# A change to a kernel

A Trainium2 kernel in raw Bass. Each change is traced through the code before it is run; then its result is given, and at the end why.

## The inputs

From the reference program:

~~~python
D_MODEL = 1024
BATCH = 1
SEQ = 256
DEPTH = 2
HEAD_DIM = 64
ATTN_HEADS = 8
ATTN_WIDTH = ATTN_HEADS * HEAD_DIM
GLA_HEADS = 4
GLA_DK = 64
GLA_DV = 128
GLA_K_WIDTH = GLA_HEADS * GLA_DK
GLA_V_WIDTH = GLA_HEADS * GLA_DV
GLA_GATE_RANK = 16
GLA_TAU = 16.0
GLA_CHUNK = 64
MIX_WIDTH = ATTN_WIDTH + GLA_V_WIDTH
IN_WIDTH = 3 * ATTN_WIDTH + 2 * GLA_K_WIDTH + 2 * GLA_V_WIDTH + GLA_GATE_RANK
D_FF = -(-8 * D_MODEL // (3 * 256)) * 256
ROPE_THETA = 500000.0
ROPE_DIM = HEAD_DIM // 4
DILATED_PATTERNS = ((128, 1), (512, 4), (2048, 16))
N_PATTERNS = len(DILATED_PATTERNS)
N_KEYS = DILATED_PATTERNS[0][0] // DILATED_PATTERNS[0][1] + 1
Q_BLOCK = 128
RMS_EPS = 1e-6
F32 = jnp.float32
DEPTH_2 = 1
N_HEADS_FOX = 8
N_HEADS_MOBA = 8
FOX_WIDTH = N_HEADS_FOX * HEAD_DIM
MOBA_WIDTH = N_HEADS_MOBA * HEAD_DIM
MIX_WIDTH_2 = FOX_WIDTH + MOBA_WIDTH
IN_WIDTH_2 = 3 * FOX_WIDTH + 3 * MOBA_WIDTH + N_HEADS_FOX
MOBA_BLOCK = 256
MOBA_TOPK = 3
MOBA_Q_CHUNK = 64
TOP_K = 4
def setup_inputs(seed=0):
    out = dict(first_inputs(seed))
    for name, value in second_inputs(seed + 1).items():
        if name != "x":
            out[name + "_2"] = value
    return out
def setup_inputs(seed=0):
    import zlib
    import numpy as np
    out = dict(_drawn_inputs(seed))
    spreads = {}
    factors = {'b_ada_2': 4.525,
     'g_pre_mix_2': 6.004,
     'g_post_mix_2': 5.861,
     'b_forget_2': 8.0,
     'rel_bias_2': 3.91,
     'g_pre_ffn_2': 2.726,
     'g_post_ffn_2': 8.0,
     'b_router_2': 6.478,
     'b_gate_up_2': 8.0,
     'b_down_2': 52.876}
    for name, (base, spread) in spreads.items():
        noise = np.random.default_rng([zlib.crc32(name.encode()), seed]).standard_normal(out[name].shape)
        drawn = base * np.exp(spread * noise) if base else spread * noise
        out[name] = jnp.asarray(drawn.astype(out[name].dtype))
    for name, factor in factors.items():
        out[name] = (out[name] * factor).astype(out[name].dtype)
    return out
~~~

## The kernel

This version passes the check below. Parts that the changes do not touch are left out, as marked.

~~~python
from contextlib import ExitStack
import concourse.bass as bass
import numpy as np
from concourse import mybir
P = 128
S = 256
T = S // P
D = 1024
KD = D // P
L = 2
HD = 64
AH = 8
# ... lines 13 to 17 left out
F = 2816
FB = F // P
# ... lines 20 to 35 left out
BANK = 512
# ... lines 37 to 40 left out
GU_CHUNKS = FB // 2
DN_BLOCKS = 3
DN_CHUNKS = -(-FB // DN_BLOCKS)
CHUNKS = IN_CHUNKS + OUT_CHUNKS + GU_CHUNKS + DN_CHUNKS
USES = CHUNKS // DENSE_SLOTS
assert USES * DENSE_SLOTS == CHUNKS
ADA_W = 512
ADA_BUFFERS = 3
ADA_STEPS = 3 * D // ADA_W * KD
# ... lines 50 to 67 left out
def constants():
# ... lines 69 to 81 left out
    cos, sin = np.ones((HD, S)), np.zeros((HD, S))
# ... lines 83 to 104 left out
    bucket = np.where(d < exact, np.maximum(d, 0), np.minimum(far, BUCKETS - 1))
    c["bucket"][np.where(d >= 0, bucket, BUCKETS), np.arange(2 * S)] = np.where(d >= 0, -1, OFF)
    c["iota"][:] = np.arange(LISTED)
    part, e, never = i // NE, i % NE, 4.0 * S
    c["over"][:, 0] = np.where(part == 0, -1, np.where(e < FIRST, part * SLOTS, never))
    c["upto_full"][:, 0] = np.where((part == 0) & (e >= FIRST), SLOTS, never)
    c["over_full"][:, 0] = np.where(e < FIRST, never, np.maximum(part // 2 * 2, 1) * SLOTS)
    order = part // 2 * NE + e
    c["before_pair"][:] = order[:, None] < order[None, :]
    c["odd"][:, 0] = 2 * LEAD + part % 2
    c["expert"][:, 0] = e
    c["pairs"][:] = np.arange(MIXED) * 2
    return np.concatenate([c[k] for k in CONST], axis=1).astype(np.float32)
PER = dict(
    x_ready=2 * T, sq_post=2 * T, sq_pre=2 * T, rstd_post=2 * T, rstd_pre=2 * T, pre_ready=2 * T,
    sq_attn=1, sq_gla=1, rstd_attn=1, rstd_gla=1, mixed_ready=1, transposed_a=3, transposed_b=3,
    ht_act=6, ht_dve=6, gains_ready=1, post_gains=32, gate_weights=48,
    q_proj=1, q_raw=1, q_rot=1, q_ready=1, k_proj=1, k_raw=1, k_rot=1, k_ready=1,
    v_proj=1, v_ready=1, gqk_proj=1, gqk_ready=1, low_proj=1, low_ready=1, z_proj=1, z_step=3,
    decay_sum=1, gv_proj=1, gv_ready=1, gr_proj=1, gr_ready=1,
    scores=AH, logits=AH, probs=AH, probs_t=AH, probs_ready=AH, attended=AH, attn_out=1,
    gla_diff=LEVELS, gla_abs=LEVELS, gla_decay=LEVELS, gla_qe=LEVELS, gla_ke=LEVELS,
    gla_scores=LEVELS + 1, gla_merged=LEVELS + 1, gla_done=1, gla_square=1, zeros_set=1,
# ... lines 128 to 134 stand in the diff
    sel_ready=1, selected=1, gathered=2, xt_act=1, xt_dve=1, wt_t=1, wt_ready=1, gu_ready=2, gu_drained=2, clipped=2,
    sig_ready=2, gated=2, actv_ready=2, act_t=2, att_ready=2, dn_chunk=2, yp_act=1, yp_dve=1, combined=1,
)
DN_CREDIT = PERG["dn_chunk"]
GU_MIXED, GU_SAME = 8, 4
MIX_AT, MIX_TILE = (1, OUT_CHUNKS + 1), (OUT_CHUNKS, OUT_CHUNKS + 1)
DN_TAIL = DN_CHUNKS - 2
DN_AT, DN_TILE = [n + 1 + (n >= DN_TAIL) for n in range(DN_CHUNKS)], (DN_TAIL + 1, DN_CHUNKS + 1)
PRE_MIX, ATTN, GLA, POST_MIX, PRE_FFN, POST_FFN = range(6)
IN_ORDER_2 = (0, 1, 2, 3, 5, 4)
USED_2 = [("q_proj", L, 1), ("k_proj", L, 1), ("v_proj", L, 1), ("q_proj", L, 2), ("v_proj", L, 2)]
FREED_2 = [("k_proj", L, 2), ("k_proj", L, 2), ("k_proj", L, 2), ("attended", L, 2 * AH),
           ("mix_done", L, MIX_AT[0]), ("mix_done", L, MIX_AT[1])]
EXPERT_SLOT = [3, 4, 2, 5, 0, 1]
USED = ([(n, 1) for n in ("q_proj", "k_proj", "v_proj", "gqk_proj", "gv_proj", "gr_proj")]
        + [("mix_done", n) for n in MIX_AT] + [("gu_done", n + 1) for n in range(GU_CHUNKS)]
        + [("dn_done", PER["dn_done"] + n) for n in DN_AT])
GAINS = (("mix_pre_norm", 0, KD), ("attn_out_norm", KD, 4), ("gla_out_norm", KD + 4, 4), ("ffn_pre_norm", 2 * KD, KD))
def times(ap, axis, n):
    return ap.unsqueeze(axis).broadcast_to(tuple(ap.shape[:axis]) + (n,) + tuple(ap.shape[axis:]))
def program(nc, A, const, out):
    ctx = ExitStack()
    with ctx:
# ... lines 158 to 163 left out
        def pb(name):
            return ctx.enter_context(nc.psum_tensor(name, [P, 2, BANK], F32))
        X = sb("X", [P, T, D])
        XN = sb("XN", [P, T, D])
        HT = sb("HT", [P, KD, S])
        ring = sb("ring", [P, RING, SLOT])
        K = sb("K", [P, NCONST])
        arena = sb("arena", [P, FB * S])
        gla = sb("gla", [P, 7 * 1024])
        prob = sb("prob", [P, 4, 3 * P])
        POSTG = sb("POSTG", [P, 2, D])
# ... lines 175 to 180 left out
        ones = sb("ones", [P, P])
# ... lines 182 to 186 left out
        modc = sb("modc", [P, L, 2 * KD])
        PA, PB, PC, PD = (pb(n) for n in ("PA", "PB", "PC", "PD"))
# ... lines 189 to 207 left out
        ACTC, ACTF = (rounded(n, [P, FB, S]) for n in ("arena", "gla"))
        ring_r = rounded("ring", [P, RING, SLOT])
        SG = gl(FB * S, 2 * P * T).rearrange("p (t n) -> p t n", t=T)
        HID = gl(FB * S + 2 * P * T, 4 * P * T).rearrange("p (u t n) -> p u t n", u=2, t=T)
        ADAB = prob[:, :, :].rearrange("p a n -> p (a n)").rearrange("p (u n) -> p u n", u=ADA_BUFFERS)
        ASUM = ring[:, 5, 0:3 * D]
        JUNK = [gl(FB * S, D), prob[:, :, :].rearrange("p a n -> p (a n)")[:, 0:D]]
# ... lines 215 to 218 left out
        GATES = [r5(3 * D, D), r5(2 * D, D)]
# ... lines 220 to 224 left out
        ADAROWS = gl(0, 2 * D)
# ... lines 226 to 228 left out
        DIST = gla[0:AH, 2 * D:2 * D + 2 * S]
# ... lines 230 to 235 left out
        YP = ar(1024, D)
# ... lines 237 to 240 left out
        BZ = [gl(2 * D * n, 2 * D) for n in (0, 1)]
        XG, XL, SIG, ACTV = (gl(4 * D + BANK * n, BANK) for n in range(4))
        BD = prob[0:NE, 0:3, :].rearrange("p a n -> p (a n)")[:, 0:D]
# ... lines 244 to 251 left out
        rt = gl(4 * D, T * (5 * NE + 32 + P)).rearrange("p (t n) -> p t n", t=T)
# ... lines 253 to 262 left out
        S_ = {}
# ... lines 264 to 284 left out
        ones_set, half_set = (sem(n) for n in ("ones_set", "half_set"))
        stored = sem("stored")
        def upto(name, l, k):
            return S_[name], l * PER[name] + k
# ... lines 289 to 296 left out
        def split(k):
            i = IN_CHUNKS + OUT_CHUNKS + k
            width = SLOT if k < GU_CHUNKS else min(DN_BLOCKS, FB - DN_BLOCKS * (k - GU_CHUNKS)) * D
# ... lines 300 to 305 left out
        def of_head(blocks, r):
            return blocks[r * HD:(r + 1) * HD].rearrange("p (a r) s -> p a r s", r=2)[:, :, r, :]
        def attention(h):
            n = h % AH
            q, k, val, bias, pair = (QF, KF, VF, BIAS_F, PC) if h < AH else (QB, KB, VB, BIAS_B, PB)
            return q[:, n // 2, :], k[:, n, :], [x[:, n * HD:(n + 1) * HD] for x in val], bias[:, n, :], pair
        block = ctx.enter_context(nc.Block())
        def layer_chunk(l, i):
            w = lambda name: A[name][bass.ds(l, 1), :, :].rearrange("l (c p) n -> p (l c) n", p=P)
            if i < IN_CHUNKS + OUT_CHUNKS:
                name, n = ("w_in", i) if i < IN_CHUNKS else ("w_out", i - IN_CHUNKS)
                src, rows, width = w(name)[:, :, n * BANK:(n + 1) * BANK], KD, BANK
            elif i < IN_CHUNKS + OUT_CHUNKS + GU_CHUNKS:
# ... lines 319 to 321 left out
            else:
                n = DN_BLOCKS * (i - IN_CHUNKS - OUT_CHUNKS - GU_CHUNKS)
                rows, width = min(DN_BLOCKS, FB - n), D
                src = w("w_down")[:, n:n + rows, :]
                if rows == 1:
                    return [(src[:, :, h * BANK:(h + 1) * BANK], h * BANK, 1, BANK) for h in range(2)]
# ... lines 328 to 330 left out
        def _(sp):
# ... lines 332 to 342 left out
            for i in range(IN_CHUNKS + OUT_CHUNKS):
# ... lines 344 to 349 left out
                src = A[name][0].rearrange("(c p) n -> p c n", p=P)[:, :, n * BANK:(n + 1) * BANK]
                for h in range(2):
                    rows = slice(h * KD // 2, (h + 1) * KD // 2)
                    sp.dma_start(ring[:, s, :].rearrange("p (c n) -> p c n", n=BANK)[:, rows, :], src[:, rows, :]) \
                        .then_inc(wfull[s], 16)
            def load_gate_up(e, x, first, waits, bias_free):
                w = A["w_gate_up_2"][0, bass.ds(e, 1), :, :].rearrange("e (c p) n -> p (e c) n", p=P)
                for c in range(4):
                    load_slot(first + c, w[:, 2 * c:2 * c + 2, :], waits[c])
                    if c == 2:
                        sp.wait_ge(*bias_free)
                        sp.dma_start(BZ[x][0:1, :], A["b_gate_up_2"][0, bass.ds(e, 1), :]).then_inc(bfull[x], 16)
            def load_down(e, q, n, wait):
                w = A["w_down_2"][0, bass.ds(e, 1), :, :].rearrange("e (c p) n -> p (e c) n", p=P)
# ... lines 364 to 380 left out
            def expert(G, x):
                return sp.value_load(items[0:1, bass.ds(2 * G + x, 1)], min_val=0, max_val=NE - 1)
# ... lines 383 to 399 left out
            for t in range(T):
                sp.wait_ge(*upto("x_ready", L, T + t + 1))
                sp.dma_start(out[0, t * P:(t + 1) * P, :], X[:, t, :]).then_inc(stored, 16)
            sp.wait_ge(stored, 16 * T)
        @block.gpsimd
        def _(pool):
            steps = [0]
            def inverse_rms(l, ev, a, b, squares, ready):
                pool.wait_ge(*squares)
                nc.gpsimd.tensor_tensor(st(1, ev, a, b), st(0, ev, a, b), eps[:, a:b], ALU.add) \
                    .then_inc(S_["pool_step"], 1)
                steps[0] += 1
                pool.wait_ge(*upto("pool_step", l, steps[0]))
                nc.gpsimd.tensor_tensor(st(2, ev, a, b), st(1, ev, a, b), half[:, a:b], ALU.pow).then_inc(ready, 1)
            def norms(l, n, post, pre):
                for t in range(T):
                    inverse_rms(l, post, t, t + 1, upto("sq_post", l, T * n + t + 1), S_["rstd_post"])
                    if pre is not None:
                        inverse_rms(l, pre, t, t + 1, upto("sq_pre", l, T + T * n + t + 1), S_["rstd_pre"])
            nc.gpsimd.memset(eps[:, :], EPS)
            nc.gpsimd.memset(half[:, :], -0.5).then_inc(half_set, 1)
            nc.gpsimd.memset(ones[:, :], 1.0).then_inc(ones_set, 1)
            pool.wait_ge(half_set, 1)
            for t in range(T):
                inverse_rms(0, PRE_MIX, t, t + 1, upto("sq_pre", 0, t + 1), S_["rstd_pre"])
# ... lines 425 to 430 stand in the diff
                last.then_inc(S_["gains_ready"], 1)
                nc.gpsimd.memset(gl(0, 1024), 0.0)
                nc.gpsimd.memset(ar(3072, 2048), 0.0)
                nc.gpsimd.memset(ring[:, 5, 0:3072], 0.0).then_inc(S_["zeros_set"], 1)
                row = lambda name: A[name][bass.ds(l, 1), :]
                pool.dma_start(WLOW[:, :, :], A["w_in"][bass.ds(l, 1), :, IN_CHUNKS * BANK:]
                               .rearrange("l (c p) n -> p (l c) n", p=P)).then_inc(S_["gate_weights"], 16)
                pool.dma_start(WGU[:, :], A["gla_w_gate_up"][bass.ds(l, 1), :, :].rearrange("l r n -> (l r) n")) \
                    .then_inc(S_["gate_weights"], 16)
                pool.dma_start(BGATE[:, :], row("gla_b_gate").rearrange("l (a p) -> p (l a)", p=P),
                               allow_slow_non_contiguous=True) \
                    .then_inc(S_["gate_weights"], 16)
                pool.dma_start(POSTG[:, 0, :], row("mix_post_norm").broadcast_to((P, D))).then_inc(S_["post_gains"], 16)
                pool.dma_start(POSTG[:, 1, :], row("ffn_post_norm").broadcast_to((P, D))).then_inc(S_["post_gains"], 16)
                for n in range(LEVELS):
                    pool.wait_ge(*upto("gla_decay", l, n + 1))
                    if n >= 2:
                        pool.wait_ge(*upto("gla_scores", l, n))
                    for r in range(2):
                        last = nc.gpsimd.tensor_tensor(of_head(KE[:, n % 2], r), of_head(GKT, r),
                                                       EDEC[r * HD:(r + 1) * HD], ALU.mult)
                    last.then_inc(S_["gla_ke"], 1)
                inverse_rms(l, ATTN, 0, T, upto("sq_attn", l, 1), S_["rstd_attn"])
                inverse_rms(l, GLA, 0, T * GH, upto("sq_gla", l, 1), S_["rstd_gla"])
                norms(l, 0, POST_MIX, PRE_FFN)
                for s in range(ADA_STEPS):
                    j, kc = divmod(s, KD)
                    if s >= ADA_BUFFERS:
                        pool.wait_ge(*upto("ada_used", l, s - ADA_BUFFERS + 1))
                    pool.dma_start(ADAB[:, s % ADA_BUFFERS, :], A["w_ada_2"][0, kc * P:(kc + 1) * P,
                                                                   bass.ds(l * (3 * D) + j * ADA_W, ADA_W)]) \
# ... lines 462 to 465 left out
            for n in range(2):
                pool.dma_start(ADAROWS[:, n * D:(n + 1) * D], A["b_ada_2"][0:1, (3 * n + 2) * D:(3 * n + 3) * D]
                               .broadcast_to((P, D))).then_inc(ada_rows_loaded, 16)
            pool.dma_start(POSTG[:, 0, :], A["g_post_mix_2"].broadcast_to((P, D))).then_inc(gates_loaded, 16)
            pool.dma_start(POSTG[:, 1, :], A["g_post_ffn_2"].broadcast_to((P, D))).then_inc(gates_loaded, 16)
# ... lines 471 to 474 left out
            for t in range(T):
                pool.dma_start(FLIPPED[:, :, t * P:P + 2 * t * P],
                               bass.AP(tensor=dist_dram.tensor, offset=P - P * t, ap=[[1, P], [2 * S, AH], [1, (t + 1) * P]])) \
# ... lines 478 to 489 left out
        def _(act):
# ... lines 491 to 499 left out
            act.dma_start(WF[:, :, :], A["w_in_2"][0, :, IN_CHUNKS * BANK:].rearrange("(c p) n -> p c n", p=P)) \
# ... lines 501 to 509 left out
            def square(src, t, ev, done):
                A_(JUNK[t], src, ACT.Square, scale=D ** -0.5, accum_out=st(0, ev, t, t + 1)).then_inc(S_[done], 1)
            def norms(l, n, rows_ready, post, pre):
                for t in range(T):
                    act.wait_ge(*rows_ready[t])
                    square(banks((PC, PD)[t]), t, post, "sq_post")
                    if pre is not None:
                        act.wait_ge(*upto("x_ready", l, T * n + t + 1))
                        square(X[:, t, :], t, pre, "sq_pre")
            def fill_ht(l, n):
                for half in range(2):
# ... lines 521 to 525 left out
                    for b in range(2):
                        c, src = 4 * half + b, (PA, PB)[half][:, 0, b * S:(b + 1) * S]
                        if l is not L:
                            last = A_((HTC if n == 2 else HT)[:, c, :], src, ACT.Copy, scale=GC[:, n * KD + c:n * KD + c + 1])
                        elif n == 1:
                            last = A_(HT[:, c, :], src, ACT.Copy)
# ... lines 532 to 534 left out
            def coarse(l, k):
# ... lines 536 to 539 left out
                A_(to, w, ACT.Copy).then_inc(S_["w_coarse"], 1)
            def hidden_coarse(l, i):
                act.wait_ge(*upto("hidden_t", l, i + 1))
                A_(ACTC[:, 2 * i:2 * i + 2, :].rearrange("p f s -> p (f s)"), PB[:, i % 2, :], ACT.Copy) \
# ... lines 544 to 561 left out
            with act.Fori(0, L) as l:
                fill_ht(l, 0)
                act.wait_ge(*upto("q_proj", l, 1))
                A_(QRAW.rearrange("p b s -> p (b s)"), banks(PC), ACT.Copy).then_inc(S_["q_raw"], 1)
                act.wait_ge(*upto("k_proj", l, 1))
                A_(KRAW.rearrange("p b s -> p (b s)"), banks(PA), ACT.Copy).then_inc(S_["k_raw"], 1)
                act.wait_ge(*upto("v_proj", l, 1))
                for t in range(T):
                    last = A_(V[t], PC[:, t, :], ACT.Copy)
                last.then_inc(S_["v_ready"], 1)
                act.wait_ge(*upto("gqk_proj", l, 1))
                A_(GQ.rearrange("p a s -> p (a s)"), PD[:, 0, :], ACT.Copy, scale=SCALE)
                act.wait_ge(*upto("zeros_set", l, 1))
                for r in range(2):
                    last = A_(of_head(GKT, r), PD[r * HD:(r + 1) * HD, 1, :].rearrange("p (a s) -> p a s", s=S), ACT.Copy)
# ... lines 577 to 587 left out
                A_(GV, PB[:, :, :], ACT.Copy).then_inc(S_["gv_ready"], 1)
                act.wait_ge(*upto("gr_proj", l, 1))
                A_(GRS, PC[:, :, :], ACT.Silu).then_inc(S_["gr_ready"], 1)
                decay(l, 0)
                for h in range(AH):
# ... lines 593 to 598 left out
                        act.wait_ge(*upto("attended", l, h - 1))
                    A_(prob[:, 2 + h % 2, :], PA[:, h % 2, 0:3 * P], ACT.Copy).then_inc(S_["probs_ready"], 1)
                act.wait_ge(*upto("attn_out", l, 1))
                for t in range(T):
                    last = A_(ar(AW * t, AW), XN[:, t, 0:AW], ACT.Square, scale=AW ** -0.5, accum_out=st(0, ATTN, t, t + 1))
                last.then_inc(S_["sq_attn"], 1)
                act.wait_ge(*upto("gla_done", l, 1))
                A_(ar(1024, 1024), banks(PD), ACT.Square, scale=GDV ** -0.5).then_inc(S_["gla_square"], 1)
                fill_ht(l, 1)
                coarse(l, 0)
                norms(l, 0, [upto("mix_done", l, n) for n in MIX_TILE], POST_MIX, PRE_FFN)
                fill_ht(l, 2)
                coarse(l, 1)
                act.wait_ge(c_loaded, 16)
                A_(cc[:, 1, :], cc[:, 0, :], ACT.Silu).then_inc(S_["c_silu"], 1)
                for i in range(GU_CHUNKS):
                    act.wait_ge(*upto("gu_done", l, i + 1))
                    if i:
                        act.wait_ge(*upto("act_done", l, i))
                    A_(SG, (PD, PA)[i % 2][:, :, 0:S], ACT.Silu).then_inc(S_["silu_done"], 1)
                    if i:
                        hidden_coarse(l, i - 1)
                    coarse(l, i + 2)
# ... lines 622 to 630 stand in the diff
                    act.wait_ge(*upto("q_proj", L, n))
                    A_(q.rearrange("p b s -> p (b s)"), banks(pair), ACT.Copy, scale=-SCALE).then_inc(S_["q_ready"], 1)
                elif k is not None:
                    act.wait_ge(*upto("k_proj", L, n))
                    act.wait_ge(zeros, 1)
                    for r in range(2):
                        last = A_(of_head(k, r), banks(pair)[r * HD:(r + 1) * HD].rearrange("p (b s) -> p b s", s=S), ACT.Copy)
                    last.then_inc(S_["k_ready"], 1)
                else:
                    act.wait_ge(*upto("v_proj", L, n))
                    for t in range(T):
                        last = A_(val[t], pair[:, t, :], ACT.Copy)
                    last.then_inc(S_["v_ready"], 1)
            def take_flipped(n):
                act.wait_ge(flipped_done, n + 1)
                act.wait_ge(gates_biased, 1)
                A_(BIAS_B.rearrange("p h n -> p (h n)")[:, n * D:(n + 1) * D], banks(PD), ACT.Copy).then_inc(bias_b_ready, 1)
            take(PC, "q_proj", 1, QF, None, None, None)
            act.wait_ge(forget_in, 1)
            A_(LF[:, 1], LF[:, 0], ACT.Abs).then_inc(forget_step, 1)
            act.wait_ge(forget_step, 1)
            A_(LF[:, 1], LF[:, 1], ACT.Exp, scale=-1.0).then_inc(forget_step, 1)
            act.wait_ge(forget_step, 2)
            A_(LF[:, 1], LF[:, 1], ACT.Ln, bias=1.0).then_inc(forget_step, 1)
            act.wait_ge(dist_done, 1)
            A_(DIST, PD[0:AH, 0, :], ACT.Copy).then_inc(dist_copied, 1)
            take(PA, "k_proj", 1, None, KF, None, kf_zeros)
            take_flipped(0)
            take(PC, "v_proj", 1, None, None, VF, None)
# ... lines 660 to 663 left out
            take(PC, "v_proj", 2, None, None, VB, None)
            take(PA, "k_proj", 2, None, KB, None, kb_zeros)
            for h in range(2 * AH):
# ... lines 667 to 671 left out
                A_(prob[:, 2 + h % 2, :], PA[:, h % 2, 0:3 * P], ACT.Copy).then_inc(S_["probs_ready"], 1)
# ... lines 673 to 680 left out
            A_(PARTED.rearrange("p u s -> p (u s)"), PA[:, 1, :], ACT.Copy).then_inc(parted, 1)
# ... lines 682 to 689 left out
            with act.Fori(0, mixed + same) as G:
                act.wait_ge(*pair_("wt_t", G, 1))
                A_(WT, PA[:, 0, 0:S], ACT.Copy).then_inc(S_["wt_ready"], 1)
# ... lines 693 to 695 left out
                for x in range(2):
                    act.wait_ge(*pair_("act_t", G, x + 1))
                    A_(ATT[x], PB[:, x, :].rearrange("p (j h n) -> p j h n", j=4, n=SLOTS), ACT.Copy) \
# ... lines 699 to 701 left out
                A_(YP[:, 0:BANK], PB[:, 0, :], ACT.Copy).then_inc(S_["yp_act"], 1)
            norms(L, 1, [pair_("combined", mixed + same, 0)] * T, POST_FFN, None)
        @block.vector
        def _(dve):
# ... lines 706 to 714 left out
            def residual(l, n, post, pre):
                for t in range(T):
# ... lines 717 to 719 left out
                    then(l, v.tensor_tensor(XN[:, t, :], banks((PC, PD)[t]), POSTG[:, n, :], ALU.mult))
                    dve.wait_ge(*upto("rstd_post", l, T * n + t + 1))
                    v.scalar_tensor_tensor(X[:, t, :], XN[:, t, :], st(2, post, t, t + 1), X[:, t, :], ALU.mult, ALU.add) \
                        .then_inc(S_["x_ready"], 1)
                    if pre is not None:
                        normed(l, n + 1, pre, t)
            def fill_ht(l, n):
                for half in range(2):
# ... lines 728 to 730 left out
                    for b in range(2):
                        c, src = 4 * half + 2 + b, (PA, PB)[half][:, 1, b * S:(b + 1) * S]
# ... lines 733 to 741 left out
            def fill_fine(l):
                dve.wait_ge(*upto("ht_dve", l, 6))
                dve.wait_ge(*upto("ht_act", l, 6))
                for c in range(KD):
                    pair, b = (PA, c) if c < KD // 2 else (PB, c - KD // 2)
# ... lines 747 to 753 left out
            def modulation(l, some):
                for s in some:
                    j, kc = divmod(s, KD)
                    acc, w = ASUM[:, j * ADA_W:(j + 1) * ADA_W], ADAB[:, s % ADA_BUFFERS, :]
                    dve.wait_ge(afull[s % ADA_BUFFERS], l * (16 * ADA_STEPS // ADA_BUFFERS) + 16 * (s // ADA_BUFFERS + 1))
                    if kc == 0:
                        ins = v.tensor_scalar(acc, w, cc[:, 1, kc:kc + 1], None, ALU.mult)
                    else:
                        dve.wait_ge(*upto("ada_used", l, s))
                        ins = v.scalar_tensor_tensor(acc, w, cc[:, 1, kc:kc + 1], acc, ALU.mult, ALU.add)
                    ins.then_inc(S_["ada_used"], 1)
            def hidden_fine(l, i):
                dve.wait_ge(*upto("hidden_coarse", l, i + 1))
                two = slice(2 * i, 2 * i + 2)
                v.tensor_tensor(ACTF[:, two, :].rearrange("p f s -> p (f s)"), PB[:, i % 2, :], ACTC[:, two, :].rearrange("p f s -> p (f s)"),
                                ALU.subtract).then_inc(S_["hidden_fine"], 1)
# ... lines 770 to 813 left out
            def merge(l, n):
                dve.wait_ge(*upto("gla_scores", l, n + 2))
                v.memset(wait_col[:, 2:3], 0.0)
                if n == LEVELS - 1:
                    last = v.tensor_copy(ACROSS, PB[:, 0, :].rearrange("p (h n) -> p h n", h=GH))
                else:
                    m = k_("level")[:, (n % LEVELS) * P:(n % LEVELS + 1) * P].bitcast(U32)
                    for t in range(T):
                        last = v.copy_predicated(MERGED[:, t], times(m, 1, GH),
                                                 PB[:, t, :].rearrange("p (h n) -> p h n", h=GH))
# ... lines 824 to 830 left out
            with dve.Fori(0, L) as l:
# ... lines 832 to 836 left out
                rope(l, KRAW, PB, "cos_k", "sin_k", QRAW, add_k, "k_ready")
# ... lines 838 to 847 left out
                for a in range(2):
                    last = v.tensor_tensor_scan(GB[:, a, :], ones[:, 0:1].broadcast_to((P, S)),
# ... lines 850 to 867 left out
                attended(l, 0, PC, 0).then_inc(S_["attn_out"], 1)
# ... lines 869 to 872 left out
                for t in range(T):
                    last = v.tensor_tensor(XN[:, t, AW:D], PD[:, t, :], GRS[:, t, :], ALU.mult)
# ... lines 875 to 880 left out
                for t in range(T):
                    w = XN[:, t, AW:D].rearrange("p (h n) -> p h n", n=GDV)
                    last = v.tensor_tensor(w, w, times(st(2, GLA, t * GH, (t + 1) * GH), 2, GDV), ALU.mult)
                last.then_inc(S_["mixed_ready"], 1)
                fill_ht(l, 1)
                fine(l, 0)
                residual(l, 0, POST_MIX, PRE_FFN)
                fill_ht(l, 2)
                fill_fine(l)
                fine(l, 1)
                dve.wait_ge(*upto("c_silu", l, 1))
                for i in range(GU_CHUNKS):
                    dve.wait_ge(*upto("silu_done", l, i + 1))
                    if i >= 2:
                        dve.wait_ge(*upto("hidden_t", l, i - 1))
                    v.tensor_tensor(HID[:, i % 2], SG, (PD, PA)[i % 2][:, :, S:2 * S], ALU.mult).then_inc(S_["act_done"], 1)
                    if i:
                        hidden_fine(l, i - 1)
                    fine(l, i + 2)
                    modulation(l, range(ADA_STEPS)[ADA_BUFFERS * i:ADA_BUFFERS * (i + 1)])
                hidden_fine(l, GU_CHUNKS - 1)
                for i in range(GU_CHUNKS, GU_CHUNKS + DN_CHUNKS - 2):
                    fine(l, i + 2)
                    modulation(l, range(ADA_STEPS)[ADA_BUFFERS * i:ADA_BUFFERS * (i + 1)])
                dve.wait_ge(*upto("ada_mod", l, 1))
                v.tensor_copy(ring[:, 5, bass.ds(3 * D - l * D, D)], banks(PA)).then_inc(S_["ada_rows"], 1)
                residual(l, 1, POST_FFN, PRE_MIX)
# ... lines 908 to 914 stand in the diff
                    last = v.tensor_tensor(modc[:, n, m * KD:(m + 1) * KD], modc[:, n, m * KD:(m + 1) * KD],
                                           badac[:, (3 * n + m) * KD:(3 * n + m + 1) * KD], ALU.add)
            then(L, last)
            for n in range(2):
                v.scalar_tensor_tensor(cols[:, 2 * n, :], modc[:, n, KD:2 * KD], 1.0, gpre[:, n, :], ALU.add, ALU.mult)
                last = v.tensor_copy(cols[:, 2 * n + 1, :], modc[:, n, 0:KD])
            last.then_inc(cols_ready, 1)
            dve.wait_ge(cols_ready, 1)
            fill_ht(L, 0)
            dve.wait_ge(ada_rows_loaded, 32)
            for n in range(2):
                last = v.tensor_tensor(GATES[n], GATES[n], ADAROWS[:, n * D:(n + 1) * D], ALU.add)
            last.then_inc(gates_biased, 1)
            dve.wait_ge(gates_biased, 1)
            dve.wait_ge(gates_loaded, 32)
            for n in range(2):
                last = v.tensor_tensor(POSTG[:, n, :], POSTG[:, n, :], GATES[n], ALU.mult)
            last.then_inc(gates_ready, 1)
            dve.wait_ge(forget_logits, 1)
            v.tensor_tensor(LF[:, 0], PB[:, 0, 0:T * AH].rearrange("p (t h) -> p t h", t=T),
                            times(brow[:, NE:NE + AH], 1, T), ALU.add).then_inc(forget_in, 1)
            dve.wait_ge(forget_step, 3)
            then(L, v.tensor_scalar(LF[:, 0], LF[:, 0], 0.0, None, ALU.min))
            v.tensor_tensor(LF[:, 0], LF[:, 0], LF[:, 1], ALU.subtract).then_inc(log_forget, 1)
            dve.wait_ge(forget_sums, 1)
            v.tensor_copy(LF[:, 2], PB[:, 0, 0:T * AH].rearrange("p (t h) -> p t h", t=T)).then_inc(forget_cum, 1)
            dve.wait_ge(forget_cum, 1)
            for h in range(AH):
# ... lines 943 to 945 left out
                row = (PD, PB)[h // 4][:, h % 4 // 2, (h % 2) * S:(h % 2 + 1) * S]
# ... lines 947 to 953 left out
            for h in range(2 * AH):
                logits(L, h, attention(h)[3], (h // AH) * T * AH + h % AH)
                if h == AH + 1:
                    dve.wait_ge(*upto("attended", L, AH))
                    attended(L, 0, PC, 0)
            dve.wait_ge(*upto("attended", L, 2 * AH))
            attended(L, T * AH, PB, AW).then_inc(S_["mixed_ready"], 1)
# ... lines 961 to 1013 left out
            then(L, v.tensor_copy(PLACES, PB[:, 0, 0:4]))
# ... lines 1015 to 1027 left out
            v.tensor_copy(items[0:1, 0:LISTED], PB[0:1, 0, 4:4 + LISTED]).then_inc(items_ready, 1)
            def select(G):
                for t in range(T):
                    last = v.tensor_tensor(SELG[:, t], times(k_("iota")[:, 1:1 + SLOTS], 1, 2),
                                           times(SLOT_OF[:, t, bass.ds(2 * G, 2)], 2, SLOTS), ALU.is_equal)
                last.then_inc(S_["selected"], 1)
                dve.wait_ge(*pair_("selected", G, 1))
                for t in range(T):
                    last = v.tensor_tensor(WG[:, t], SELG[:, t], times(GATE_OF[:, t, bass.ds(2 * G, 2)], 2, SLOTS), ALU.mult)
# ... lines 1037 to 1047 left out
            with dve.Fori(0, mixed + same) as G:
# ... lines 1049 to 1065 left out
                v.tensor_copy(YP[:, BANK:D], PB[:, 1, :]).then_inc(S_["yp_dve"], 1)
            residual(L, 1, POST_FFN, None)
        @block.tensor
        def _(pe):
# ... lines 1070 to 1073 left out
            def transposes(l, n):
                for t in range(T):
# ... lines 1076 to 1079 left out
                    for c in range(KD):
                        pair, b = (PA, c) if c < KD // 2 else (PB, c - KD // 2)
# ... lines 1082 to 1090 left out
            def project_t(l, i, pair, done):
                w = weights(l, i)
                w = w.rearrange("p (c n) -> p c n", n=BANK)
# ... lines 1094 to 1100 left out
            def project(l, i, pair, done):
                w = weights(l, i)
                w = w.rearrange("p (c n) -> p c n", n=BANK)
# ... lines 1104 to 1108 left out
            def project_out(l):
                transposes(l, 1)
                for n in range(OUT_CHUNKS):
                    w = weights(l, IN_CHUNKS + n).rearrange("p (c n) -> p c n", n=BANK)
                    for t in range(T):
                        for c in range(KD):
                            if n + t == 0:
                                ht_ready(l, 1, c)
                            last = mm((PC, PD)[t][:, n, :], HT[:, c, t * P:(t + 1) * P], w[:, c, :], start=c == 0,
# ... lines 1118 to 1120 left out
            def transpose_hidden(l, i):
                pe.wait_ge(*upto("act_done", l, i + 1))
                if i >= 2:
                    pe.wait_ge(*upto("hidden_fine", l, i - 1))
                for b in range(2):
                    for t in range(T):
                        last = nc.tensor.transpose(PB[:, i % 2, b * S + t * P:b * S + (t + 1) * P],
                                                   HID[:, i % 2, t, b * P:(b + 1) * P], ident)
                last.then_inc(S_["hidden_t"], 1)
# ... lines 1130 to 1148 left out
                    last = nc.tensor.transpose(PA[:, h % 2, b * P:(b + 1) * P], prob[:, h % 2, b * P:(b + 1) * P], ident)
                last.then_inc(S_["probs_t"], 1)
            def attend(l, h, val=None, pair=PC):
                pe.wait_ge(*upto("probs_ready", l, h + 1))
                pt = prob[:, 2 + h % 2, :]
                to = slice(h % AH * HD, (h % AH + 1) * HD)
                val = [V[0][:, to], V[1][:, to]] if val is None else val
                mm(pair[:, 0, to], pt[:, 0:P], val[0], start=True, stop=True)
                mm(pair[:, 1, to], pt[:, P:2 * P], val[0], start=True, stop=False)
                mm(pair[:, 1, to], pt[:, 2 * P:3 * P], val[1], start=False, stop=True).then_inc(S_["attended"], 1)
            def level(l, n):
                if n >= 0:
                    pe.wait_ge(*upto("gla_qe", l, n + 1))
                    pe.wait_ge(*upto("gla_ke", l, n + 1))
                    pe.wait_ge(*upto("gla_merged", l, n + 1))
                q, k = (GQ, GKT) if n < 0 else (QE[:, n % 2], KE[:, n % 2])
                for h in range(GH):
                    if n == LEVELS - 1:
                        last = mm(PB[:, 0, h * P:(h + 1) * P], k[:, h, 0:P], q[:, h // 2, P:S], start=True, stop=True)
                        continue
                    for t in range(T):
                        cols = slice(t * P, (t + 1) * P)
                        last = mm(PB[:, t, h * P:(h + 1) * P], k[:, h, cols], q[:, h // 2, cols], start=True, stop=True)
# ... lines 1172 to 1181 stand in the diff
                pe.wait_ge(*upto("q_raw", l, 1))
                rotate(l, QRAW, PD, "q_rot")
                project(l, 2, PC, "v_proj")
                pe.wait_ge(*upto("k_raw", l, 1))
                rotate(l, KRAW, PB, "k_rot")
                pe.wait_ge(*upto("q_ready", l, 1))
                project_t(l, 3, PD, "gqk_proj")
                pe.wait_ge(*upto("gate_weights", l, 48))
                for c in range(KD):
                    last = mm(PA[0:GR, 0, 0:S], WLOW[:, c, :], HT[:, c, :], start=c == 0, stop=c == KD - 1)
                last.then_inc(S_["low_proj"], 1)
                pe.wait_ge(*upto("k_ready", l, 1))
                project(l, 4, PB, "gv_proj")
                pe.wait_ge(*upto("low_ready", l, 1))
                for a in range(2):
                    last = mm(PA[:, 1, a * S:(a + 1) * S], WGU[:, a * P:(a + 1) * P], LOW[:, :], start=True, stop=True)
                last.then_inc(S_["z_proj"], 1)
                pe.wait_ge(*upto("v_ready", l, 1))
                project(l, 5, PC, "gr_proj")
                pe.wait_ge(*upto("gqk_ready", l, 1))
                score(l, 0)
                pe.wait_ge(*upto("gv_ready", l, 1))
                level(l, -1)
# ... lines 1205 to 1217 left out
                    mm(PD[:, 0, cols], MERGED[:, 0, h, :], GV[:, 0, cols], start=True, stop=True)
                    mm(PD[:, 1, cols], ACROSS[:, h, :], GV[:, 0, cols], start=True, stop=False)
                    last = mm(PD[:, 1, cols], MERGED[:, 1, h, :], GV[:, 1, cols], start=False, stop=True)
                last.then_inc(S_["gla_done"], 1)
                project_out(l)
                transposes(l, 2)
                for i in range(GU_CHUNKS):
                    pe.wait_ge(*upto("w_fine", l, i + 1))
                    wf, wc = (w.rearrange("p (u c n) -> p c u n", u=2, c=KD) for w in split(i)[2:])
                    if i >= 2:
                        pe.wait_ge(*upto("act_done", l, i - 1))
                    for t in range(T):
                        acc = (PD, PA)[i % 2][:, t, :].rearrange("p (u n) -> p u n", u=2)
                        rows = slice(t * P, (t + 1) * P)
                        for c in range(KD):
                            if i + t == 0:
                                ht_ready(l, 2, c)
                            mm(acc, HTC[:, c, rows], wc[:, c], start=c == 0, stop=False)
                            mm(acc, HTC[:, c, rows], wf[:, c], start=False, stop=False)
                        if i + t == 0:
                            pe.wait_ge(*upto("ht_fine", l, 1))
                        for c in range(KD):
                            last = mm(acc, HTF[:, c, rows], wc[:, c], start=False, stop=c == KD - 1)
# ... lines 1241 to 1259 stand in the diff
                                  for w in split(GU_CHUNKS + f // DN_BLOCKS)[2:])
                        for t in tiles:
                            rows = slice(t * P, (t + 1) * P)
                            for n in range(2):
                                acc, at = (PC, PD)[t][:, n, :], slice(n * BANK, (n + 1) * BANK)
                                mm(acc, ACTC[:, f, rows], wc[:, at], start=f == 0, stop=False)
                                mm(acc, ACTC[:, f, rows], wf[:, at], start=False, stop=False)
# ... lines 1267 to 1275 stand in the diff
                    pe.wait_ge(flipped_loaded, 32)
                else:
                    pe.wait_ge(bias_b_ready, n)
                for b in range(2):
                    at = (2 * n + b) * BANK
                    last = mm(PD[:, b, :], k_("flip"), FLIPPED.rearrange("p h n -> p (h n)")[:, at:at + BANK], start=True,
                              stop=True)
                last.then_inc(flipped_done, 1)
            project_t(L, 0, PC, "q_proj")
            for t in range(T):
                for c in range(KD):
                    last = mm(PB[:, 0, t * AH:(t + 1) * AH], HT[:, c, t * P:(t + 1) * P], WF[:, c, :], start=c == 0,
                              stop=c == KD - 1)
            last.then_inc(forget_logits, 1)
            pe.wait_ge(rel_one, 1)
            pe.wait_ge(rel_loaded, 16)
            mm(PD[0:AH, 0, :], REL[:, :], k_("bucket", BUCKETS + 1), start=True, stop=True).then_inc(dist_done, 1)
            project_t(L, 1, PA, "k_proj")
            flip(0)
            pe.wait_ge(log_forget, 1)
            upto_, lf = k_("upto"), LF[:, 0]
            mm(PB[:, 0, 0:AH], upto_, lf[:, 0, :], start=True, stop=True)
            mm(PB[:, 0, AH:2 * AH], ones[:, :], lf[:, 0, :], start=True, stop=False)
            mm(PB[:, 0, AH:2 * AH], upto_, lf[:, 1, :], start=False, stop=True).then_inc(forget_sums, 1)
            pe.wait_ge(*upto("q_ready", L, 1))
            project(L, 2, PC, "v_proj")
# ... lines 1302 to 1306 left out
            project(L, 4, PC, "v_proj")
            pe.wait_ge(bias_b_ready, 3)
            pe.wait_ge(forget_cum, 1)
            for h in range(AH):
                row = (PD, PB)[h // 4][:, h % 4 // 2, (h % 2) * S:(h % 2 + 1) * S]
                w = [lf[:, t, h:h + 1].broadcast_to((P, P)) for t in range(T)]
                mm(row[:, 0:P], w[0], upto_, start=True, stop=True)
                mm(row[:, P:S], w[0], ones[:, :], start=True, stop=False)
# ... lines 1315 to 1330 left out
            attend(L, 2 * AH - 1, attention(2 * AH - 1)[2], PB)
# ... lines 1332 to 1342 left out
            mm(PA[:, 0, NE:2 * NE], ones[:, :], MASK(0)[:, 0:NE], start=True, stop=False)
            mm(PA[:, 0, NE:2 * NE], k_("before"), MASK(1)[:, 0:NE], start=False, stop=True)
            for t in range(T):
                last = mm(PA[:, 0, 2 * NE:2 * NE + 1], MASK(t), ones[:, 0:1], start=t == 0, stop=t == T - 1)
            last.then_inc(ranks_done, 1)
            pe.wait_ge(flags_ready, 1)
            mm(PB[:, 0, 0:1], k_("before"), FLAGS[:, 0:1], start=True, stop=True)
            mm(PB[:, 0, 1:2], k_("before_pair"), FLAGS[:, 1:2], start=True, stop=True)
            mm(PB[:, 0, 2:4], ones[:, :], FLAGS, start=True, stop=True).then_inc(places_done, 1)
# ... lines 1352 to 1362 left out
            mm(PB[0:1, 0, 4:4 + LISTED], k_("expert"), PERM, start=True, stop=True).then_inc(items_done, 1)
# ... lines 1364 to 1372 left out
            def gate_up(x, slots, loaded, bias, biased, release):
                for c in range(KD):
# ... lines 1375 to 1377 left out
                    for u in range(2):
                        for h in range(2):
                            at = (c % 2) * 2 * D + (2 * u + h) * BANK
                            last = mm(PA[h * SLOTS:(h + 1) * SLOTS, u, :], XT[:, c, x * SLOTS:(x + 1) * SLOTS],
                                      ring[:, s, at:at + BANK], start=c == 0, stop=False)
# ... lines 1383 to 1385 left out
                for u in range(2):
                    for h in range(2):
                        at = (2 * u + h) * BANK
                        last = mm(PA[h * SLOTS:(h + 1) * SLOTS, u, :], ones[:, 0:SLOTS], bias[:, at:at + BANK],
                                  start=False, stop=True)
                last.then_inc(S_["gu_ready"], 1)
            def down(slots, loaded):
                for q in range(2):
                    for x in range(2):
                        pe.wait_ge(efull[slots[q][x]], loaded)
                    for j in range(4):
                        for n in range(2):
                            for x in range(2):
                                last = mm(PB[x * SLOTS:(x + 1) * SLOTS, n, :], ATT[x][:, j, q, :],
                                          ring[:, slots[q][x], j * D + n * BANK:j * D + (n + 1) * BANK],
                                          start=q + j == 0, stop=q + j == 4)
                    last.then_inc(S_["dn_chunk"], 1)
            def items_pair(G, gate_ups, downs):
# ... lines 1404 to 1412 left out
                for x in range(2):
                    pe.wait_ge(*pair_("actv_ready", G, x + 1))
                    for j in range(4):
                        last = nc.tensor.transpose(PB[:, x, j * P:(j + 1) * P], ACTV[:, j * P:(j + 1) * P], ident)
# ... lines 1417 to 1423 left out
                for t in range(T):
                    for n in range(2):
                        last = mm((PC, PD)[t][:, n, :], WT[:, t * P:(t + 1) * P], YP[:, n * BANK:(n + 1) * BANK], start=False,
# ... lines 1427 to 1431 left out
            pe.wait_ge(*upto("x_ready", L, T))
            for t in range(T):
                for n in range(2):
                    mm((PC, PD)[t][:, n, :], PARTED[0:NE, 1, t * P:(t + 1) * P], BD[:, n * BANK:(n + 1) * BANK], start=True,
# ... lines 1436 to 1455 left out
def kernel(**inputs):
# ... lines 1457 to 1466 left out
    out = nc.dram_tensor("out", (1, S, D), F32, kind="ExternalOutput").ap()
    program(nc, A, const, out)
    return run_bass_kernel_spmd(nc, [arrays], core_ids=[0]).results[0]["out"]
~~~

## The check

Each version is built for the chip and then run in the instruction-level simulator with its race detector on. The run must end, and the outputs must be finite and agree with the reference within bounds. A version can fail by a data race, a semaphore race, a deadlock, NaN or inf, wrong values, a read of memory that it has not written, or a refusal by the build. The simulator fills memory that was never written with NaN and refuses most reads of bytes that still belong to an earlier tile.

## Change 1, to the kernel above

~~~diff
--- before.py
+++ after.py
@@ -128,7 +128,7 @@
     mix_done=OUT_CHUNKS + 1, dn_done=DN_CHUNKS + 1, gu_done=GU_CHUNKS, silu_done=GU_CHUNKS, act_done=GU_CHUNKS,
     ht_fine=1, w_coarse=GU_CHUNKS + DN_CHUNKS, w_fine=GU_CHUNKS + DN_CHUNKS, hidden_t=GU_CHUNKS,
     hidden_coarse=GU_CHUNKS, hidden_fine=GU_CHUNKS,
-    c_silu=1, ada_used=ADA_STEPS, ada_mod=1, ada_rows=1, ada_cols=1,
+    c_silu=1, ada_used=ADA_STEPS, ada_mod=2, ada_rows=1, ada_cols=1,
     dve_step=12, pool_step=2 + 4 * T,
 )
 PERG = dict(
@@ -425,6 +425,7 @@
             pool.wait_ge(gains_loaded, 64)
             with pool.Fori(0, L) as l:
                 steps[0] = T
+                pool.wait_ge(*upto("ada_cols", l, 1))
                 pool.wait_ge(*upto("pre_ready", l, T))
                 for _, at, n in GAINS:
                     last = nc.gpsimd.tensor_copy(GC[:, at:at + n], gain_all[:, bass.ds(l * n + L * at, n)])
@@ -622,9 +623,9 @@
                 hidden_coarse(l, GU_CHUNKS - 1)
                 for k in range(GU_CHUNKS + 2, GU_CHUNKS + DN_CHUNKS):
                     coarse(l, k)
-                act.wait_ge(*upto("ada_mod", l, 1))
-                A_(modc[:, bass.ds(l, 1), :], PB[:, 0:1, 0:2 * KD], ACT.Copy).then_inc(S_["ada_cols"], 1)
                 norms(l, 1, [upto("dn_done", l, PER["dn_done"] + n) for n in DN_TILE], POST_FFN, PRE_MIX)
+                act.wait_ge(*upto("ada_mod", l, 2))
+                A_(modc[:, bass.ds(l, 1), :], PC[:, 0:1, 0:2 * KD], ACT.Copy).then_inc(S_["ada_cols"], 1)
             fill_ht(L, 0)
             def take(pair, done, n, q, k, val, zeros):
                 if q is not None:
@@ -908,7 +909,7 @@
                 assert steps[0] == PER["dve_step"], steps
             steps[0] = 0
             dve.wait_ge(small_loaded, 16 * 7)
-            dve.wait_ge(*upto("ada_cols", L, 0))
+            dve.wait_ge(*upto("ada_cols", L, 1))
             dve.wait_ge(*upto("ada_rows", L, 0))
             for n in range(2):
                 for m in range(2):
@@ -1172,10 +1173,12 @@
                 last.then_inc(S_["gla_scores"], 1)
             pe.sem_inc(S_["dn_done"], PER["dn_done"])
             pe.sem_inc(S_["dn_chunk"], DN_CREDIT)
+            pe.sem_inc(S_["ada_cols"], 1)
             pe.wait_ge(ident_loaded, 16)
             pe.wait_ge(ones_set, 1)
             with pe.Fori(0, L) as l:
                 transposes(l, 0)
+                pe.wait_ge(*upto("ada_cols", l, 1))
                 project_t(l, 0, PC, "q_proj")
                 project_t(l, 1, PA, "k_proj")
                 pe.wait_ge(const_loaded, 16)
@@ -1241,19 +1244,20 @@
                     last.then_inc(S_["gu_done"], 1)
                     if i:
                         transpose_hidden(l, i - 1)
-                transpose_hidden(l, GU_CHUNKS - 1)
-                pe.wait_ge(*upto("hidden_fine", l, GU_CHUNKS))
-                tail = DN_BLOCKS * DN_TAIL
-                for tiles, blocks in ((range(T), range(tail)), ((0,), range(tail, FB)), ((1,), range(tail, FB))):
-                    if tiles == (0,):
-                        pe.wait_ge(*upto("ada_used", l, ADA_STEPS))
-                        for n in range(2 * KD):
-                            mm(PB[:, 0, n:n + 1], ASUM[:, n * P:(n + 1) * P], ones[:, 0:1], start=True, stop=True)
-                        for n in range(2):
-                            last = mm(PA[:, n, :], ones[:, :], ASUM[:, 2 * D + n * BANK:2 * D + (n + 1) * BANK],
-                                      start=True, stop=True)
-                        last.then_inc(S_["ada_mod"], 1)
+                tail, one, both = DN_BLOCKS * DN_TAIL, ((0,), (1,)), range(T)
+                for tiles, blocks in (*((t, range(DN_BLOCKS)) for t in one), (both, range(DN_BLOCKS, tail)),
+                                      *((t, range(tail, FB)) for t in one)):
+                    if tiles == (1,) and blocks[0] == 0:
+                        transpose_hidden(l, GU_CHUNKS - 1)
                     for f in blocks:
+                        if f % 2 == 0 and tiles != (1,):
+                            pe.wait_ge(*upto("hidden_fine", l, f // 2 + 1))
+                        if f == FB - 2 and tiles == (0,):
+                            pe.wait_ge(*upto("ada_used", l, ADA_STEPS))
+                            for n in range(2):
+                                last = mm(PA[:, n, :], ones[:, :], ASUM[:, 2 * D + n * BANK:2 * D + (n + 1) * BANK],
+                                          start=True, stop=True)
+                            last.then_inc(S_["ada_mod"], 1)
                         if f % DN_BLOCKS == 0 and tiles != (1,):
                             pe.wait_ge(*upto("w_fine", l, GU_CHUNKS + f // DN_BLOCKS + 1))
                         wf, wc = (w.rearrange("p (f n) -> p f n", n=D)[:, f % DN_BLOCKS]
@@ -1267,9 +1271,13 @@
                                 last = mm(acc, ACTF[:, f, rows], wc[:, at], start=False, stop=f == FB - 1)
                         if f == FB - 1 or f % DN_BLOCKS == DN_BLOCKS - 1 and tiles != (0,):
                             last.then_inc(S_["dn_done"], 1)
+                pe.wait_ge(*upto("x_ready", l, T + 1))
+                for n in range(2 * KD):
+                    last = mm(PC[:, 0, n:n + 1], ASUM[:, n * P:(n + 1) * P], ones[:, 0:1], start=True, stop=True)
+                last.then_inc(S_["ada_mod"], 1)
                 pe.wait_ge(*upto("ada_rows", l, 1))
-                pe.wait_ge(*upto("ada_cols", l, 1))
             transposes(L, 0)
+            pe.wait_ge(*upto("ada_cols", L, 1))
             def flip(n):
                 if n == 0:
                     pe.wait_ge(dist_copied, 1)
~~~

### Trace

1. Hunks in order.
 - `ada_mod` goes from 1 to 2 per layer.
 - Pool waits on `ada_cols` at the layer start.
 - ACT copies `modc` after `norms`, from PC instead of PB, at `ada_mod` 2.
 - After the loop DVE waits `upto("ada_cols", L, 1)`.
 - PE gives `ada_cols` a credit of 1 and waits on it after `transposes(l, 0)`.
 - The down loop is reordered: tile 0 f 0..2, tile 1 f 0..2, both 3..17, tile 0 18..21, tile 1 18..21. `transpose_hidden(10)` moves inside it, and the row sums move to f = 20.
 - The column sums move to PC bank 0 after `x_ready`.
 - PE's end-of-layer `ada_cols` wait goes, and one appears after `transposes(L, 0)`.

2. `ada_cols` numbers. The credit makes 1; ACT adds 1 per layer, giving 2 and 3. PE and Pool at l=0 wait for 1 (the credit), at l=1 for 2. `upto("ada_cols", L, 1)` is 3, both layers done. Can the credit be mistaken for an ACT increment? ACT's first follows `ada_mod` 2, set by PE matmuls issued after the credit, so the order is fixed. Closed.

3. `ada_mod` numbers. Layer 0 reaches 1 (rows) and 2 (columns), layer 1 reaches 3 and 4. DVE's `upto("ada_mod", l, 1)` is 1 and 3; ACT's `upto(..., 2)` is 2 and 4. Each matches its matmul group.

4. `dn_done` counts. FB=22, DN_CHUNKS=8, DN_TAIL=6, tail=18. Tile 0 at f=2 gives none; tile 1 at f=2 gives 1; both at f=5,8,11,14,17 give 2..6; tile 0 at f=21 gives 7; tile 1 gives 8 at f=20 and 9 at f=21. `DN_AT` is 1..6, 8, 9 and `DN_TILE` is (7, 9). The meaning holds: count 1 comes only after both tiles used block 0. `tiles == (1,)` with a range is False, as intended.

5. Are all hidden chunks waited for? Tile 0: f=0 waits `hidden_fine` 1, f=2 waits 2. Both: f=3 belongs to chunk 1, already waited; f=4 waits 3, f=16 waits 9, f=17 is chunk 8. Tile 0: f=18 waits 10, f=20 waits 11. Tile 1 always follows tile 0 over the same f. `hidden_fine` waits `hidden_coarse`, so ACTC is covered too.

6. Early accumulators. Gate-up chunk 10 uses PD (`i % 2 == 0`), chunk 9 uses PA. Tile 0's first blocks write PC only, which gate-up does not touch; its earlier contents were consumed by `residual(l, 0)` before `transposes(l, 2)` had its input. Does tile 1 overwrite PD while ACT or DVE reads chunk 10? `transpose_hidden(10)` runs first and waits `act_done` 11, and that DVE multiply follows `silu_done` 11. PD is free. The same transpose waits `hidden_fine` 9, freeing PB bank 0 of chunk 8. `start=f == 0` opens each of the four banks once, with no other matmul into them until f=21.

7. Deadlock around the moved transpose. PE needs `w_fine` 12 at f=0. That is `fine(l, 11)` in DVE trip i=9, fed by `coarse(l, 11)` in ACT trip 9 after `gu_done` 10. Neither needs `hidden_t` 11. After tile 0's three blocks PE transposes chunk 10. ACT then passes `hidden_coarse(10)` and DVE `hidden_fine(10)`. At f=3 `w_fine` 13 comes from `fine(12)` in trip 10, before `hidden_fine(10)`. At f=6 `w_fine` 14 comes from the later loop, where buffer reuse can at most await tile 1's count 1, already issued. No cycle. The split buffers' own waits are in left-out lines, but their counts kept their meaning (step 4).

8. The row sums at f=20 wait `ada_used` 48. Modulation steps 45..47 are in DVE trip i=15, after `fine(l, 17)`, which is `w_fine` 18, already needed at f=18. `w_fine` 19, needed at f=21, comes in trip 16. No circle. PA was last read for chunk 9, before `act_done` 10. DVE copies PA after `ada_mod` 1, writing slot 5 at 3D (l=0) or 2D (l=1). The late column matmuls read `ASUM` 0:2D, so no overlap.

9. PC for the columns. PE waits `upto("x_ready", l, 3)`: residual 0 gives two, residual 1 tile 0 the third. That step needed `rstd_post`, hence ACT's square of PC, and follows DVE's multiply reading PC. So both readers of PC are finished. Concurrent work on tile 1 reads PD, other banks; the Trainium skill's PSUM page puts the hazard per bank and quadrant. Sixteen single-column `start=True` matmuls do not accumulate, so clearing bits costs nothing.

10. ACT's copy after `norms`: DVE's residual does not wait on `ada_cols`, so `x_ready` arrives, PE issues the columns, ACT copies. The next PC write is `project_t(l, 0, PC, ...)`, behind the new wait on `ada_cols`; after the loop the same wait precedes `project_t(L, 0, PC, ...)`. `transposes` before the wait writes PA and PB: PA is guarded by `ada_rows`, PB by `hidden_fine` 11.

11. Slot 5 reuse. PE now reads `ASUM` after the residual, so Pool's `memset(ring[:, 5, 0:3072])` of the next layer could overtake it with only `pre_ready`. The added Pool wait on `ada_cols` (2 at l=1) implies the matmuls completed. Other next-layer producers shown follow `q_proj`, hence PE's wait. After the loop `GATES` lie at 2D and above. What Pool zeroes in the left-out lines after the loop, and behind which wait, does not show.

12. Junk buffers. `JUNK[0]` covers SG and HID: `dn_done` 7 comes after all hidden transposes. `JUNK[1]` covers ADAB: `dn_done` 9 comes after PE's wait on `ada_used` 48. The operand shapes [P,1,16] of `modc` and PC agree.

13. Forecast: a pass. The riskiest new access is the late `ASUM` read with PC bank 0 as target; `upto("x_ready", l, T + 1)` closes the bank and the `ada_cols` waits of PE and Pool close the reuse. What remains is an unprinted writer of slot 5 after the loop, which would be a data race.

Verdict before the run: it passes the check (chance of passing: 77 in 100).

### Result

The version passed the check.

## Why change 1 passed

A near version failed with a data race:

~~~text
RaceCondition: Single-core race (core 0)
WRITE(ring) without proper synchronization with prior op READ(ring) which is PE instruction #1229, but this WRITE is only synchronized with PE instructions through #1220.
Prior Instruction I-4901 :  PE Matmult out=[dt.float32@PC_set+8:[[1024, 128], [1, 1]]] in=[dt.float32@ones_set:[[128, 128], [1, 1]], dt.float32@ring_set+21504:[[24576, 128], [1, 128]]] start_tensor_calc=True stop_tensor_calc=True tile_size=(128, 128) tile_position=(0, 0) 
Current Instruction I-1015 :  PL Memset out=[dt.float32@ring_set+20480:[[24576, 128], [1, 3072]]] mode=Const constant=0  update:S[zeros_set]++1
~~~

From that version to this one:

~~~diff
--- before.py
+++ after.py
@@ -426,4 +426,5 @@
             with pool.Fori(0, L) as l:
                 steps[0] = T
+                pool.wait_ge(*upto("ada_cols", l, 1))
                 pool.wait_ge(*upto("pre_ready", l, T))
                 for _, at, n in GAINS:
@@ -909,5 +910,5 @@
             steps[0] = 0
             dve.wait_ge(small_loaded, 16 * 7)
-            dve.wait_ge(*upto("ada_cols", L, 0))
+            dve.wait_ge(*upto("ada_cols", L, 1))
             dve.wait_ge(*upto("ada_rows", L, 0))
             for n in range(2):
@@ -1173,9 +1174,10 @@
             pe.sem_inc(S_["dn_done"], PER["dn_done"])
             pe.sem_inc(S_["dn_chunk"], DN_CREDIT)
+            pe.sem_inc(S_["ada_cols"], 1)
             pe.wait_ge(ident_loaded, 16)
             pe.wait_ge(ones_set, 1)
             with pe.Fori(0, L) as l:
                 transposes(l, 0)
-                pe.wait_ge(*upto("ada_cols", l, 0))
+                pe.wait_ge(*upto("ada_cols", l, 1))
                 project_t(l, 0, PC, "q_proj")
                 project_t(l, 1, PA, "k_proj")
@@ -1276,4 +1278,5 @@
                 pe.wait_ge(*upto("ada_rows", l, 1))
             transposes(L, 0)
+            pe.wait_ge(*upto("ada_cols", L, 1))
             def flip(n):
                 if n == 0:
~~~

The change moves PE's column sums, `mm(PC[:, 0, n:n + 1], ASUM[:, n * P:(n + 1) * P], ...)`, to the end of the trip: they now run after `upto("x_ready", l, T + 1)`, so slot 5 of `ring` is still being read while the next trip of Pool can already start. Pool's `memset(ring[:, 5, 0:3072], 0.0)` covers the first 3072 columns, `ASUM` among them.

`pre_ready` comes from DVE's residual, which does not wait for those matmuls. The line that orders them is Pool's `pool.wait_ge(*upto("ada_cols", l, 1))`. With the credit `pe.sem_inc(S_["ada_cols"], 1)` it asks for 1 at l=0 and 2 at l=1; the second comes from ACT's copy of PC, after `ada_mod` reaches 2, hence after all sixteen matmuls.

The near version lacks that Pool wait. Its message names this pair: a PE read of `ring` at element 21504, which is column 1024 of slot 5, starting at 20480 (n=8), against Pool's 3072-column memset updating `zeros_set`. PE was known only through #1220; the read is #1229.

The rule comes from the message and the code: a write by another engine needs a wait that implies the earlier read's completion. PC is closed separately: `x_ready` follows both readers of tile 0, and PE waits on `ada_cols` before `project_t(l, 0, PC, "q_proj")`.

On a chip. No chip run of this version is shown, and a pass in the simulator leaves that open.

The trace in hindsight. The forecast was right. Step 11 decided it: it named Pool's memset of slot 5 and the added Pool wait, the pair in the near version's message. One step is inexact. Step 12 says `JUNK[0]` covers SG and HID and `JUNK[1]` covers ADAB; each is D = 1024 columns wide, so `JUNK[0]` covers SG and only `HID[:, 0]`, and `JUNK[1]` covers two of ADAB's three buffers. The waits it names hold anyway. The counts recompute: `ada_cols` 1, 2, 3; `ada_mod` 1 to 4; `dn_done` 1 to 9. Steps 7 and 8 rested partly on left-out buffer waits, and step 11 left the post-loop slot 5 writers open; the pass settles both doubts for the simulator.

To carry over. When reads of a shared buffer are moved later in a loop body, check which wait now orders the next trip's first writer on another engine behind them, and run its count for each trip.
